# A change to a kernel

A Trainium2 kernel in raw Bass. Each change is traced through the code before it is run; then its result is given, and at the end why.

## The inputs

From the reference program:

~~~python
D_MODEL = 1024
BATCH = 1
SEQ = 256
DEPTH = 1
GLA_HEADS = 4
GLA_DK = 64
GLA_DV = 128
GLA_LOWRANK = 16
GLA_TAU = 16.0
GLA_CHUNK = 64
MOBA_HEADS = 8
MOBA_DH = 64
MOBA_BLOCK = 256
MOBA_TOPK = 3
MOBA_QCHUNK = 128
REL_BUCKETS = 32
REL_MAX_DIST = 128
MEM_LEN = 256
MEM_HEADS = 4
MEM_DH = 128
N_GROUPS = 4
EXPERTS_PER_GROUP = 8
N_EXPERTS = N_GROUPS * EXPERTS_PER_GROUP
TOPK_IN_GROUP = 2
D_EXPERT = 512
MOE_BLOCK = 128
EPS = 1e-6
GLA_QK = GLA_HEADS * GLA_DK
GLA_V = GLA_HEADS * GLA_DV
MOBA_W = MOBA_HEADS * MOBA_DH
MEM_W = MEM_HEADS * MEM_DH
IN_SPLITS = (GLA_QK, GLA_QK, GLA_V, GLA_V, GLA_LOWRANK, MOBA_W, MOBA_W, MOBA_W, D_MODEL, D_MODEL)
D_IN = sum(IN_SPLITS)
SPLIT_POINTS = tuple(sum(IN_SPLITS[:i + 1]) for i in range(len(IN_SPLITS) - 1))
DEPTH_2 = 2
DIFF_HEADS = 4
DIFF_HEAD_DIM = 64
DIFF_WIDTH = DIFF_HEADS * 2 * DIFF_HEAD_DIM
SB_HEADS = 8
SB_HEAD_DIM = 64
SB_WIDTH = SB_HEADS * SB_HEAD_DIM
IN_COLS = 3 * DIFF_WIDTH + 3 * SB_WIDTH + 2 * D_MODEL
def setup_inputs(seed=0):
    out = dict(first_inputs(seed))
    for name, value in second_inputs(seed + 1).items():
        if name != "x":
            out[name + "_2"] = value
    return out
def setup_inputs(seed=0):
    import zlib
    import numpy as np
    out = dict(_drawn_inputs(seed))
    spreads = {}
    factors = {'g_mem': 4.167,
     'g_cross': 3.888,
     'b_gate_2': 8.0,
     'diff_subln_2': 4.814,
     'norm_ffn_2': 3.074,
     'norm_final_2': 8.043,
     'g_moe': 3.242,
     'b_router_group': 8.0,
     'b_router_expert': 3.523}
    for name, (base, spread) in spreads.items():
        noise = np.random.default_rng([zlib.crc32(name.encode()), seed]).standard_normal(out[name].shape)
        drawn = base * np.exp(spread * noise) if base else spread * noise
        out[name] = __import__('jax').numpy.asarray(drawn.astype(out[name].dtype))
    for name, factor in factors.items():
        out[name] = (out[name] * factor).astype(out[name].dtype)
    return out
~~~

## The kernel

This version passes the check below. Parts that the changes do not touch are left out, as marked.

~~~python
import math
from contextlib import ExitStack
import concourse.bass as bass
import numpy as np
from concourse import mybir
F32 = mybir.dt.float32
F32R = mybir.dt.float32r
BF16 = mybir.dt.bfloat16
I32 = mybir.dt.int32
U32 = mybir.dt.uint32
ALU = mybir.AluOpType
ACT = mybir.ActivationFunctionType
AX = mybir.AxisListType.X
P = 128
T = 256
# ... lines 16 to 19 left out
BIG = 1.0e30
# ... lines 21 to 31 left out
CA = dict(ident=(0, 128), later=(128, 128), earlier=(256, 128), ones=(384, 128), m64=(512, 64), iota=(576, 128))
CA_W = 704
CB = dict(cos=(0, 256), sin=(256, 256), causal=(512, 384), strict=(896, 384))
# ... lines 35 to 45 left out
def constants():
# ... lines 47 to 51 left out
    put(0, CA, "ident", np.eye(P))
    put(0, CA, "later", (i[:, None] < i[None, :]).astype(np.float32))
    put(0, CA, "earlier", (i[:, None] > i[None, :]).astype(np.float32))
    put(0, CA, "ones", np.ones((P, P)))
# ... lines 56 to 62 left out
    diag = np.where(i[None, :] <= q, 0.0, -BIG)
    put(CA_W, CB, "causal", np.concatenate([diag, np.zeros((P, P)), diag], 1))
    strict = (i[:, None] < i[None, :]).astype(np.float32)
    put(CA_W, CB, "strict", np.concatenate([strict, np.ones((P, P)), strict], 1))
# ... lines 67 to 73 left out
GATE_HALVES = [[] for _ in range(8)]
for _i in range(12):
    GATE_HALVES[2 * (_i // 3) + (_i % 3 == 2)].append((("ga2", "ga3", "gb0", "gb1", "gb2", "gb3")[_i // 2], _i % 2))
def group_plan():
# ... lines 78 to 82 left out
    for h in range(2, 8):
        g += [("zg2", "zg3", "zm0", "zm1", "zm2", "zm3")[h - 2], f"mt_{h}"]
        if h + 2 < 8:
            g += [f"ms{h + 2}"]
        if h % 2 == 0:
            g += [f"mo{h // 2}"]
    g += [f"pa{i}" for i in range(4)] + [f"pb{i}" for i in range(4)] + [f"ou{i}" for i in range(4)]
    g += ["n_cross", "cq0", "cq1"] + [f"cs{h}" for h in range(4)]
    g += ["ct0", "ct1", "co0", "ct2", "co1", "ct3", "co2", "co3"]
    g += [f"cw{i}" for i in range(4)]
    first = list(g)
    second = []
    for l in range(LAYERS):
        s = ["n_attn", "dq0", "dq1", "dk0", "dk1"] if l else ["dq0", "n_attn", "dq1", "dk0", "dk1"]
        s += ["nr", "dv0", "dv1", "ds0", "de0",
             "sq0", "sq1"] + (["n_final"] if l == 0 else []) + ["dt0", "ds1", "de1", "sk0", "sk1", "do0", "dt1", "ds2", "de2", "sv0", "sv1", "do1",
             "dt2", "ds3", "de3", "bz0", "bz1", "ga0", "do2", "dt3", "ba0", "ga1", "do3"]
# ... lines 100 to 106 stand in the diff
                s += [f"bo{h // 2}"]
        s += [f"pa{i}" for i in range(4)] + [f"pb{i}" for i in range(4)] + [f"ou{i}" for i in range(4)]
        s += ["n_ffn"]
        for j in range(11):
            if l + 1 == LAYERS and j == TURN_AT:
                s += [f"xt{i}" for i in range(4)]
            s += [f"fg{j}", f"fu{j}"]
        s += [f"fo{i}" for i in range(4)]
        second += [n if n == "n_final" else f"{n}.{l}" for n in s]
    plan, use = {}, [0] * 8
    bank = 0
    for name in first:
        plan[name] = (bank, use[bank])
        use[bank] += 1
        bank = (bank + 1) % 8
# ... lines 122 to 136 left out
FIRST_CHUNKS = [("ckv_k", "kc1"), ("ckv_v", "vc1"), ("qk", "qk1"), ("v", "v1"), ("r", "r1"), ("qm", "qm1"),
                ("km", "km1"), ("vm", "vm1"), ("zg0", "zg1"), ("zg1", "zg3"), ("zm0", "zm1"), ("zm1", "zm3"),
                ("proj_gla", "pa3"), ("proj_moba", "pb3"), ("out0", "ou1"), ("out1", "ou3"), ("cq", "cq1"),
                ("co", "cw3")]
LAYER_CHUNKS = ([("dq", "dq1"), ("dk", "dk1"), ("dv", "dv1"), ("sq", "sq1"), ("sk", "sk1"), ("sv", "sv1"),
                 ("ga0", "ga1"), ("ga1", "ga3"), ("gb0", "gb1"), ("gb1", "gb3"), ("proj_diff", "pa3"),
# ... lines 143 to 160 left out
SPLIT_NORMS = ["n_mix", "n_ffn.0", "n_ffn.1"]
APPLIED = ["n_mix", "n_cross", "n_moe", "n_final", "n_ffn.0", "n_ffn.1"]
def build(nc, a, out):
    with ExitStack() as ctx:
        def sb(name, shape, dt=F32):
            return ctx.enter_context(nc.sbuf_tensor(name, shape, dt))
        def sem(name):
            return ctx.enter_context(nc.semaphore(name))
        tail_hn = sb("tail_hn", [P, 4096])
        tail, hn = tail_hn[:, 0:2048], tail_hn[:, 2048:4096].rearrange("p (k n) -> p k n", k=KT)
        xres = sb("xres", [P, KT, T])
        ca = sb("ca", [P, CA_W])
        cb = sb("cb", [P, CB_W])
        gcol = sb("gcol", [P, 128])
        SQ = sb("SQ", [P, 2048])
# ... lines 176 to 181 stand in the diff
                ("G", 6144),
                ("SZ", 4096),
                ("KV", 2048),
                ("ring", RING * 4096)))
            ring = ring[:, :].rearrange("p (s n) -> p s n", s=RING)
        hnr = sb("hnr", [P, 2, KT, T], F32R)
        Gr = sb("Gr", [P, 6144], F32R)
        SKr = sb("SKr", [P, 6144], F32R)
        sb("raw_space", [P, RAW * 4096])
        parts = sb("parts", [P, 4, 4096], F32R)
        ps = [ctx.enter_context(nc.psum_tensor(f"bank{i}", [P, HALF], F32)) for i in range(8)]
        hankel_dram = nc.dram_tensor("hankel_rows", (8, 384), F32, kind="Internal").ap()
        def view(t, at, *dims):
            n = int(np.prod(dims))
            v = t[:, at:at + n]
# ... lines 197 to 204 left out
        ident, later, earlier, ones, m64, iota = (const(ca, CA, n) for n in CA)
        cosT, sinT, causal, strict = (const(cb, CB, n) for n in CB)
# ... lines 207 to 254 left out
        stick = [TMP[:, 384 * i:384 * i + 384] for i in range(4)]
# ... lines 256 to 270 left out
        def small(at, n):
            return view(rt, at, TB, n)
        d4, e4, oh4, same4, nth4, off4 = (small(8 * i, 4) for i in range(6))
        near, near2, same, nth, oh1, oh2 = (small(64 + 64 * i, 32) for i in range(6))
        gm, m1, m2, dm, ex2, pg, w1, w2 = (small(448 + 2 * i, 1) for i in range(8))
        tok_root, mem_tok_root = sm[:, 84:86], sm[:, 86:88]
        lam_s, lam_e, lam, subs = sm[:, 64:68], sm[:, 68:72], sm[:, 72:74], sm[:, 74:75]
        dq, dk, dv = view(G, 0, 4, T), view(G, 1024, 4, T), view(G, 2048, TB, HALF)
        dq_turned, dk_turned = view(tail, 0, 4, T), view(tail, 1024, 4, T)
        attn_root, attn_tok_root = KV[:, 1536:1792], sm[:, 86:88]
        ga, gb = view(hx, 0, KT, T), view(hx, 2048, KT, T)
        bq, bk, bv = view(G, 3072, 4, T), view(G, 4096, 4, T), view(G, 5120, TB, HALF)
        od = dq
        p1 = [KV[:, 384 * i:384 * i + 384] for i in range(2)]
        p2 = [KV[:, 768 + 384 * i:768 + 384 * i + 384] for i in range(2)]
        lbeta = [tail[:, 384 * i:384 * i + 384] for i in range(2)]
# ... lines 287 to 292 stand in the diff
        tail_parts = [parts[:, 2 * (SPLIT.index(f"down3.{LAYERS - 1}") % 2) + which, 0:2048].rearrange("p (k n) -> p k n", k=2)
                      for which in range(2)]
        gain_row = tail_hn[:, 2048:3072]
        sq_sum, sq_mean = sm[:, 88:92], sm[:, 94:96]
        bank_full = [sem(f"bank_full{i}") for i in range(8)]
        bank_free = [sem(f"bank_free{i}") for i in range(8)]
        slot_landed = [sem(f"slot_landed{i}") for i in range(RAW)]
        store_landed = [sem(f"store_landed{i}") for i in range(5)]
        over_landed = [sem(f"over_landed{i}") for i in range(3)]
        tail_landed, const_in, rows_in, mem_in, x_in, bias_in, small_in, router_in, cb_in, lam_in = (
            sem(n) for n in ("tail_landed", "const_in", "rows_in", "mem_in", "x_in", "bias_in", "small_in",
                             "router_in", "cb_in", "lam_in"))
        urow_masked, urow_stored, hankel_in = sem("urow_masked"), sem("urow_stored"), sem("hankel_in")
        high_made, low_made, down_used = sem("high_parts_made"), sem("low_parts_made"), sem("down_chunk_used")
        hn_high, hn_split, z_high, z_split = sem("hn_high"), sem("hn_split"), sem("z_high"), sem("z_split")
        hid_high, hid_split = sem("hid_high"), sem("hid_split")
        first_high, first_split, second_high = sem("first_out_high"), sem("first_out_split"), sem("second_out_high")
        hid_silu, hid_scaled = sem("hid_silu"), sem("hid_scaled")
        last_landed = [sem(f"last_down_landed{i}") for i in range(2)]
        first_landed, weight_ready, weight_root = sem("first_half_landed"), sem("weight_ready"), sem("weight_root")
        xg_ready, xg_high, xg_split = sem("x_by_gain"), sem("x_by_gain_high"), sem("x_by_gain_split")
        dve_chain, act_chain = sem("dve_chain"), sem("act_chain")
        eps_ready, sq_ready, h_ready = sem("eps_ready"), sem("sq_ready"), sem("h_ready")
        gla_softplus, gla_diffs, gla_exps, gla_scaled = (sem(n) for n in ("gla_softplus", "gla_diffs", "gla_exps", "gla_scaled"))
        hsq_ready, og_ready, merged_ready = sem("hsq_ready"), sem("og_ready"), sem("merged_ready")
        logit_ready, exp_ready, prob_ready = sem("logit_ready"), sem("exp_ready"), sem("prob_ready")
        z_sig, rotated = sem("z_sigmoid"), sem("rotated")
        route_diff, route_exp, mask_ready, keys_ready, count_ready = (sem(n) for n in (
            "route_diff", "route_exp", "mask_ready", "keys_ready", "count_ready"))
        sq_added = sem("squares_added")
        first_quarter = sem("first_quarter_split")
        first_mem_landed, mem_high, mem_root_ready = sem("first_mem_half_landed"), sem("mem_high"), sem("mem_root_ready")
        cross_high, cross_split, oc_high = sem("cross_high"), sem("cross_split"), sem("cross_out_high")
        gain_in, x_turned, tail_high, tail_split = sem("gain_in"), sem("x_turned"), sem("tail_high"), sem("tail_split")
        sum_made, mean_made, last_root = sem("sum_made"), sem("mean_made"), sem("last_root_made")
        y_gained, y_first, y_second = sem("y_gained"), sem("y_first_half"), sem("y_second_half")
        sb_low, tables_rounded = sem("sb_low"), sem("tables_rounded")
        still, low_rank_blank = sem("filler_ready"), sem("low_rank_blank")
        turned_in = {n: sem(n + "_turned_in") for n in ("dq", "dk0", "dk1")}
        attn_root_ready = sem("attn_root_ready")
# ... lines 333 to 339 stand in the diff
            moe_sems.append({n: sem(tag + n) for n in (
                "used", "gather_done", "guT_done", "selT_done",
                "gu_a", "gu_d", "silu_made", "sel_made", "selw_made", "xe_out", "hidT_out", "selT_out", "y_out")})
        def b(name):
            return ps[PLAN[name][0]]
        def full(eng, name):
            eng.wait_ge(bank_full[PLAN[name][0]], PLAN[name][1] + 1)
        def room(eng, name):
            if PLAN[name][1]:
                eng.wait_ge(bank_free[PLAN[name][0]], PLAN[name][1])
        def fin(ins, name):
            ins.then_inc(bank_full[PLAN[name][0]], 1)
        def emptied(eng, name):
            eng.wait_ge(bank_free[PLAN[name][0]], PLAN[name][1] + 1)
        def freed(ins, name):
            ins.then_inc(bank_free[PLAN[name][0]], 1)
# ... lines 356 to 366 left out
        def _(sp):
# ... lines 368 to 389 left out
            offs = dict(qk=0, v=512, r=1024, qm=1552, km=2064, vm=2576, zg0=3088, zg1=3600, zm0=4112, zm1=4624)
# ... lines 391 to 465 left out
            for l in range(LAYERS):
                off2 = dict(dq=0, dk=512, dv=1024, sq=1536, sk=2048, sv=2560, ga0=3072, ga1=3584, gb0=4096, gb1=4608)
# ... lines 468 to 499 left out
        def _(pool):
# ... lines 501 to 514 left out
            for l in range(LAYERS):
# ... lines 516 to 521 left out
                for h in range(8):
                    high_part, low_part = rem_parts[h % 2]
                    pool.wait_ge(sb_rem, 8 * l + h + 1)
                    nc.gpsimd.tensor_tensor(low_part, lrem[h % 2], high_part.bitcast(F32), ALU.subtract).then_inc(sb_low, 1)
        @block.tensor
        def _(pe):
# ... lines 528 to 556 left out
            def split_by_turns(chunk, src, names, fresh):
                for name in names:
                    room(pe, name)
                for j in range(4):
# ... lines 561 to 564 left out
                    for mt in range(2 * len(names)):
                        at = T * (mt % 2)
                        for k in (2 * j, 2 * j + 1):
# ... lines 568 to 571 left out
                            for i, (ws, xs) in enumerate(PASSES):
                                m = mm(b(names[mt // 2])[:, at:at + T], part(chunk, ws)[:, k, P * mt:P * mt + P], src[xs][:, k, :],
                                       start=mt % 2 == 0 and k == 0 and i == 0, stop=mt % 2 == 1 and k == KT - 1 and i == 2,
                                       skip_group_check=True)
# ... lines 576 to 600 left out
            def norm_sum(name):
# ... lines 602 to 604 left out
                for k in range(2 if name in ADDED else KT):
                    if name not in ADDED and k % 2 == 0:
                        pe.wait_ge(sq_ready, 4 * NORMS.index(name) + k // 2 + 1)
                    m = mm(b(name)[:, 0:T], ones, SQ[:, T * k:T * k + T], start=k == 0, stop=k == (1 if name in ADDED else KT - 1))
                fin(m, name)
            def to_features(src, names, skip_room=False):
                for j, name in enumerate(names):
                    room(pe, name)
                    for kk in range(2):
                        for tb in range(TB):
                            m = tr(b(name)[:, kk * T + tb * P:kk * T + tb * P + P],
                                   src[:, tb, (2 * j + kk) * P:(2 * j + kk + 1) * P], ident)
# ... lines 617 to 624 left out
            m = tr(b("gains")[:, 0:NROWS], grows, ident[0:NROWS, 0:NROWS])
# ... lines 626 to 637 left out
            def turn_mem_root():
# ... lines 639 to 641 left out
                for tb in range(TB):
                    m = tr(b("mr")[:, P * tb:P * tb + P], mem_root[:, P * tb:P * tb + P], ident)
# ... lines 644 to 673 left out
            def causal_turn(name, p):
                room(pe, name)
                tr(b(name)[:, 0:P], p[:, 0:P], ident)
                tr(b(name)[:, P:T], p[:, P:T], ident)
                m = tr(b(name)[:, T:T + P], p[:, T:T + P], ident)
# ... lines 679 to 686 left out
            for tb in range(TB):
                for t in range(2):
                    m = tr(b("kt")[:, T * tb + P * t:T * tb + P * t + P], ex[2][:, t, P * tb:P * tb + P], ident)
# ... lines 690 to 741 left out
            def head_norm_sum(names, at):
                pe.wait_ge(hsq_ready, at)
                for i, name in enumerate(names):
                    room(pe, name)
                    m = mm(b(name)[:, :], ones, hsq[:, 2 * i:2 * i + 2, :], start=True, stop=True)
# ... lines 747 to 760 left out
            for h in range(2, 8):
                chunk, name = ("zg1", "zm0", "zm1")[(h - 2) // 2], ("zg2", "zg3", "zm0", "zm1", "zm2", "zm3")[h - 2]
# ... lines 763 to 804 left out
            def cross_turn(h):
# ... lines 806 to 808 left out
                for kb in range(2):
                    for tb in range(TB):
                        m = tr(b(name)[:, T * kb + P * tb:T * kb + P * tb + P], cprob[h][:, tb, P * kb:P * kb + P], ident)
# ... lines 812 to 826 left out
            def route_logits(ks):
                for k in ks:
                    pe.wait_ge(h_ready, 8 * APPLIED.index("n_moe") + k + 1)
                    for tb in range(TB):
                        m = mm(b("route")[:, 36 * tb:36 * tb + 36], hn[:, k, P * tb:P * tb + P], wr[:, k, :],
                               start=k == 0 and tb == 0, stop=k == KT - 1, skip_group_check=True)
                return m
            def token_sums(name, ks, first, last):
                for k in ks:
                    for tb in range(TB):
                        m = mm(b(name)[:, tb:tb + 1], SQ[:, T * k + P * tb:T * k + P * tb + P], ones[:, 0:1],
                               start=first and k == ks[0] and tb == 0, stop=last and k == ks[-1], skip_group_check=True)
# ... lines 839 to 842 left out
            for j in range(4):
                name = f"cw{j}"
                room(pe, name)
                for ks in (range(3), (3,)):
                    for half in range(2):
                        for k in ks:
# ... lines 849 to 851 left out
                            for i, (ws, xs) in enumerate(PASSES):
                                m = mm(b(name)[:, T * half:T * half + T], part("co", ws)[:, k, P * (2 * j + half):P * (2 * j + half) + P],
                                       oc_parts[xs][:, k, :], start=half == 0 and k == 0 and i == 0, stop=half == 1 and k == 3 and i == 2,
                                       skip_group_check=True)
# ... lines 856 to 863 left out
            def start_from_residual(tiles):
                for ft in tiles:
                    mm(ps[4 + ft // 2][:, T * (ft % 2):T * (ft % 2) + T], ident, xres[:, ft, :], start=ft % 2 == 0, stop=False,
                       skip_group_check=True)
            for bank in range(4, 8):
                pe.wait_ge(bank_free[bank], BEFORE_EXPERTS[bank])
            for j in range(4):
                name = f"ht{j}"
                room(pe, name)
                for kk in range(4):
                    m = tr(b(name)[:, P * kk:P * kk + P], hn[:, 4 * (j % 2) + kk, P * (j // 2):P * (j // 2) + P], ident)
# ... lines 875 to 879 left out
            mm(b("rank")[:, 0:64], later_b, msk, start=True, stop=False, skip_group_check=True)
            for at in (32, 64):
                mm(b("rank")[:, at:at + 32], ones_b, msk[:, 0:32], start=False, stop=False, skip_group_check=True)
            m = mm(b("rank")[:, 64:96], ones_b, msk[:, 32:64], start=False, stop=True, skip_group_check=True)
# ... lines 884 to 903 left out
            def combine():
                for c in range(4):
                    for half in range(2):
                        r, ft = 64 * half, 4 * half + c
                        m = mm(ps[4 + ft // 2][:, T * (ft % 2):T * (ft % 2) + T], y[r:r + 64, P * c:P * c + P], selT[r:r + 64, :],
                               start=False, stop=False, skip_group_check=True)
                return m
            def turn_weights(s, n):
                pe.wait_ge(s["selw_made"], 4 * n + 4)
                for tb in range(TB):
                    m = tr(ps[3][:, P * tb:P * tb + P], selw[:, tb, :], ident)
                m.then_inc(s["selT_done"], 1)
            def pair(s, n, g, store_of, landed_of, first=False, last=False):
                if last:
                    filler(0, 3, ones, xres[:, 0:2, :])
# ... lines 919 to 992 left out
            for i in range(4):
                m = mm(ps[4 + i][:, 0:1], zero[0:P, 0:P], zero[:, P:P + 1], start=False, stop=True, skip_group_check=True)
                fin(m, f"acc{i}")
            for l in range(LAYERS):
# ... lines 997 to 1008 left out
                for tb in range(TB):
                    m = tr(b("nr" + x)[:, P * tb:P * tb + P], attn_root[:, P * tb:P * tb + P], ident)
# ... lines 1011 to 1034 left out
                split_t("sv" + x, ["sv0" + x, "sv1" + x], z_parts)
                diff_out(1)
                diff_turn(2)
                diff_scores(3)
                def sb_scores(h):
                    name = f"bz{h}{x}"
                    r = 64 * (h % 2)
                    room(pe, name)
                    mm(b(name)[:, 0:T], bk[r:r + 64, h // 2, 0:P], bq[r:r + 64, h // 2, :], start=True, stop=True)
                    m = mm(b(name)[:, T:T + P], bk[r:r + 64, h // 2, P:T], bq[r:r + 64, h // 2, P:T], start=True, stop=True)
                    fin(m, name)
                def sb_after_sum(h):
                    name = f"ba{h}{x}"
                    room(pe, name)
                    pe.wait_ge(tables_rounded, 1)
                    pe.wait_ge(sb_rem, 8 * l + h + 1)
# ... lines 1051 to 1062 stand in the diff
                sb_scores(0)
                sb_scores(1)
                split_tile("ga0" + x, z_parts, "ga0" + x, 0)
                split_tile("ga0" + x, z_parts, "ga0" + x, 1)
                diff_out(2)
                diff_turn(3)
                split_tile("ga0" + x, z_parts, "ga1" + x, 2)
                split_tile("ga0" + x, z_parts, "ga1" + x, 3)
                sb_after_sum(0)
                diff_out(3)
                for h in range(8):
                    if h in (0, 2, 4):
                        sb_scores(h + 2)
                        sb_scores(h + 3)
                    if h in (2, 4, 6):
                        sb_after_sum(h + 1)
                    for i, (name, half) in enumerate(GATE_HALVES[h]):
# ... lines 1080 to 1091 left out
                for j in range(1, 11):
                    if l + 1 == LAYERS and j == TURN_AT:
                        for i in range(4):
                            room(pe, f"xt{i}{x}")
                            for kk in range(4):
                                m = tr(b(f"xt{i}{x}")[:, P * kk:P * kk + P], xres[:, 4 * (i % 2) + kk, P * (i // 2):P * (i // 2) + P], ident)
# ... lines 1098 to 1101 left out
                for c in range(5):
                    for kk in range(4):
# ... lines 1104 to 1107 left out
                        if l + 1 == LAYERS:
                            for tb in range(TB):
                                for i, (xs, ws) in enumerate(PASSES):
                                    for half in range(2):
                                        m = mm(b(f"fo{2 * tb + half}{x}")[:, :], hid_parts[xs][:, f, P * tb:P * tb + P],
                                               part(f"down{c}{x}", ws)[:, kk, HALF * half:HALF * half + HALF],
                                               start=f == 0 and i == 0, stop=False, skip_group_check=True)
                        for mt in range(8 if l + 1 < LAYERS else 0):
                            for i, (ws, xs) in enumerate(PASSES):
                                m = mm(b(f"fo{mt // 2}{x}")[:, T * (mt % 2):T * (mt % 2) + T],
                                       part(f"down{c}{x}", ws)[:, kk, P * mt:P * mt + P], hid_parts[xs][:, f, :],
                                       start=f == 0 and i == 0 and mt % 2 == 0, stop=False, skip_group_check=True)
                    m.then_inc(down_used, 1)
                if l + 1 == LAYERS:
                    pe.wait_ge(tail_split, 1)
                    pe.wait_ge(hid_split, 11 * (l + 1))
                    for i in range(4):
                        tb, half = i // 2, i % 2
                        for kk in range(2):
                            for xs, ws in PASSES:
                                m = mm(b(f"fo{i}{x}")[:, :], hid_parts[xs][:, 20 + kk, P * tb:P * tb + P],
                                       tail_parts[ws][:, kk, HALF * half:HALF * half + HALF],
                                       start=False, stop=kk == 1 and (xs, ws) == PASSES[2], skip_group_check=True)
# ... lines 1131 to 1134 left out
                for mt in range(8):
                    for kk in range(2):
                        m = mm(b(f"fo{mt // 2}{x}")[:, T * (mt % 2):T * (mt % 2) + T], tail_w[:, kk, P * mt:P * mt + P],
                               hid_raw[10 % 3][:, kk, :], start=False, stop=kk == 1, skip_group_check=True)
# ... lines 1139 to 1141 left out
        def _(act):
# ... lines 1143 to 1273 left out
            for h in range(2, 8):
# ... lines 1275 to 1279 left out
                take(("zg2", "zg3", "zm0", "zm1", "zm2", "zm3")[h - 2], two(z1, h) if h < 4 else two(z2, h - 4))
                if h == 2:
                    high("zm0", [1])
                if h in (3, 4):
                    high("zm1", [h - 3])
# ... lines 1285 to 1381 left out
            for l in range(LAYERS):
# ... lines 1383 to 1406 left out
                def sb_exps(h):
                    for i in (h, h + 1):
                        full(act, f"bz{i}{x}")
                        last = A(stick[i % 4], b(f"bz{i}{x}")[:, 0:384], ACT.Abs, scale=64 ** -0.5)
                    link(last)
                    for i in (h, h + 1):
                        last = A(stick[i % 4], stick[i % 4], ACT.Exp, scale=-1.0)
                    link(last)
                def sb_softplus(h):
                    for i in (h, h + 1):
                        if i > 1:
                            act.wait_ge(sb_exp, 8 * l + i - 1)
                        A(lbeta[i % 2], b(f"bz{i}{x}")[:, 0:384], ACT.Relu, scale=-(64 ** -0.5))
                        A(stick[i % 4], stick[i % 4], ACT.Ln, bias=1.0).then_inc(sb_logs, 1)
                def sb_weights(h):
                    emptied(act, f"ba{h}{x}")
                    A(stick[h % 4], lbeta[h % 2], ACT.Exp).then_inc(sb_exp, 1)
# ... lines 1424 to 1444 left out
                high("ga1" + x, [0])
                high("ga1" + x, [1])
# ... lines 1447 to 1519 left out
        def _(dve):
# ... lines 1521 to 1536 left out
            def residual(names, at=0):
                for j, name in enumerate(names, at):
                    full(dve, name)
                    freed(v.tensor_tensor(two(xres, j), src_of(name, two(xres, j)), two(xres, j), ALU.add), name)
# ... lines 1541 to 1552 left out
            def add_squares(name, j):
# ... lines 1554 to 1559 left out
                v.tensor_tensor(SQ[:, 0:512], SQ[:, 512 * j:512 * j + 512], SQ[:, 0:512], ALU.add).then_inc(sq_added, 1)
# ... lines 1561 to 1565 left out
            def low(chunk, halves=(0, 1), beside=False):
                r = SPLIT.index(chunk)
                for i in halves:
                    if not beside:
                        dve.wait_ge(high_made, 2 * r + i + 1)
                    at = slice(2048 * i, 2048 * i + 2048)
                    v.tensor_tensor(parts[:, 2 * (r % 2) + 1, at], ring[:, CHUNK[chunk][0], at],
                                    parts[:, 2 * (r % 2), at].bitcast(F32), ALU.subtract).then_inc(low_made, 1)
# ... lines 1574 to 1577 left out
            v.memset(urow, -BIG).then_inc(urow_masked, 1)
# ... lines 1579 to 1604 left out
            low("ckv_k", [1])
# ... lines 1606 to 1611 left out
            low("ckv_v")
# ... lines 1613 to 1621 left out
            low("qk", [0])
# ... lines 1623 to 1627 left out
            low("qk", [1])
            low("v")
            full(dve, "alr")
            freed(v.tensor_copy(alr, b("alr")[:, 0:T]), "alr")
            low("r")
# ... lines 1633 to 1635 left out
            for t in range(2):
                last = v.tensor_scalar(za[:, t, :], b("alpha")[:, T * t:T * t + T], gain("b_alpha", t), None, ALU.add)
            freed(last, "alpha")
            low("qm")
            dve.wait_ge(gla_softplus, 1)
            link(v.scalar_tensor_tensor(t1, za, 0.0, t1, ALU.min, ALU.subtract))
            for t in range(2):
                for n in range(4):
                    last = v.tensor_tensor_scan(bcum[:, t, 64 * n:64 * n + 64], ones[:, 0:64], t1[:, t, 64 * n:64 * n + 64],
                                                0.0, ALU.mult, ALU.add)
# ... lines 1646 to 1650 left out
            low("km")
            low("vm")
# ... lines 1653 to 1663 left out
            low("zg0")
# ... lines 1665 to 1675 left out
            def moba_logits(h):
                p = prob[h % 2]
                full(dve, f"ms{h}")
                v.scalar_tensor_tensor(p[:, 0:P], b(f"ms{h}")[:, 0:P], 64 ** -0.5, bias[:, h, P:T], ALU.mult, ALU.add)
                freed(v.scalar_tensor_tensor(p[:, P:384], b(f"ms{h}")[:, P:384], 64 ** -0.5, bias[:, h, :], ALU.mult, ALU.add), f"ms{h}")
# ... lines 1681 to 1701 left out
            for hp in range(2):
                last = v.scalar_tensor_tensor(states[:, 1, hp, :], states[:, 0, hp, :], decay[:, hp, 1:2],
                                              b("ko")[:, P * hp:P * hp + P], ALU.mult, ALU.add)
            freed(last, "ko")
            emptied(dve, "ko")
            for hp in range(2):
                last = v.scalar_tensor_tensor(states[:, 2, hp, :], states[:, 1, hp, :], decay[:, hp, 2:3],
                                              b("ke")[:, T + P * hp:T + P * hp + P], ALU.mult, ALU.add)
            freed(last, "ke")
            moba_norm(1)
            low("zg1")
# ... lines 1713 to 1717 left out
            for e, name in enumerate(("ie", "io")):
                full(dve, name)
                o2 = og[:, e:4:2, 64:T]
                freed(v.tensor_tensor(o2, b(name)[:, :].rearrange("p (a c) -> p a c", c=T)[:, :, 64:T], o2, ALU.add), name)
# ... lines 1722 to 1729 left out
                for i in range(2):
                    dve.wait_ge(first_high, 2 * n + i + 1)
                    v.tensor_tensor(two(first_parts[1], i), two(o, i), two(first_parts[0], i).bitcast(F32), ALU.subtract).then_inc(first_split, 1)
            def second_lows(name, n, i):
                dve.wait_ge(second_high, 4 * n + i + 1)
                freed(v.tensor_tensor(second_parts[1][:, i, :], b(name)[:, 0:T], second_parts[0][:, i, :].bitcast(F32), ALU.subtract), name)
            head_squares(og)
            full(dve, "mt_0")
            moba_logits(2)
            full(dve, "mt_1")
            moba_logits(3)
            for h in range(2, 8):
                moba_norm(h)
                if h % 2 == 0:
                    second_lows(f"mo{h // 2 - 1}", 0, h // 2 - 1)
# ... lines 1745 to 1750 stand in the diff
                    link(last)
# ... lines 1752 to 1758 stand in the diff
            second_lows("mo3", 0, 3)
            def xg_low(l, j):
                dve.wait_ge(xg_high, 4 * l + j + 1)
                v.tensor_tensor(two(z_parts[1], j), two(hn, j), two(z_parts[0], j).bitcast(F32), ALU.subtract).then_inc(xg_split, 1)
            def z_low(n, j):
                dve.wait_ge(z_high, 4 * n + j + 1)
                v.tensor_tensor(two(z_parts[1], j), two(ga if n else z1, j), two(z_parts[0], j).bitcast(F32), ALU.subtract).then_inc(z_split, 1)
            def cross_low(j):
                dve.wait_ge(cross_high, j + 1)
                v.tensor_tensor(two(hn_parts[1], j), two(hn, j), two(hn_parts[0], j).bitcast(F32), ALU.subtract).then_inc(cross_split, 1)
            def merge(x, n):
                za_, zb_ = (ga, gb) if n else (z1, z2)
                for z, names, c in ((za_, "pa", 2 * n + 1), (zb_, "pb", 2 * n + 2)):
                    dve.wait_ge(z_sig, c)
                    for j in range(4):
                        name = f"{names}{j}{x}"
                        if names == "pb" and j == 0:
                            low("out0" + x, [0])
                        full(dve, name)
                        freed(v.tensor_tensor(two(z, j), src_of(name, two(z, j)), two(z, j), ALU.mult), name)
                        if names == "pa" and j < 2:
                            low(("proj_sb" if x else "proj_moba") + x, [j])
                        if names == "pb":
                            emptied(dve, name)
                            v.tensor_tensor(two(za_, j), two(za_, j), two(zb_, j), ALU.add).then_inc(merged_ready, 1)
                            if j == 0:
                                low("out0" + x, [1])
# ... lines 1786 to 1791 left out
                low("out1" + x)
                for j in range(4):
                    residual([f"ou{j}{x}"], j)
                    emptied(dve, f"ou{j}{x}")
                    if not x:
# ... lines 1797 to 1801 left out
                        if j in (1, 2):
                            low("cq", [j - 1])
                    else:
# ... lines 1805 to 1809 left out
                        if j == 1:
                            low("ffn0" + x)
# ... lines 1812 to 1816 left out
            low("co")
# ... lines 1818 to 1847 left out
            v.tensor_copy(later_b, later)
# ... lines 1849 to 1854 left out
            for j in range(4):
# ... lines 1856 to 1858 left out
                if j in (1, 2):
                    dve.wait_ge(sq_ready, 4 * NORMS.index("n_moe") + j + 1)
                    v.tensor_tensor(SQ[:, 0:512], SQ[:, 512 * j:512 * j + 512], SQ[:, 0:512], ALU.add).then_inc(sq_summed, 1)
                    dve.wait_ge(sq_summed, j)
            for u in range(2):
                v.tensor_tensor(halves[:, SLOTS * u:SLOTS * u + SLOTS], ident[:, 2 * SLOTS * u:2 * SLOTS * u + SLOTS],
                                ident[:, 2 * SLOTS * u + SLOTS:2 * SLOTS * u + 2 * SLOTS], ALU.add)
# ... lines 1866 to 1872 left out
            for tb in range(TB):
                last = v.scalar_tensor_tensor(lg[:, tb, :], b("route")[:, 36 * tb:36 * tb + 36], tok_root[:, tb:tb + 1], brow,
                                              ALU.mult, ALU.add)
# ... lines 1876 to 1881 left out
            def first_of(dst, value, top, n, eq, count, resets):
                link(v.tensor_tensor(eq, value, bc(top, n), ALU.is_equal))
                link(v.tensor_tensor_scan(flat(count), resets, flat(eq), 0.0, ALU.mult, ALU.add))
# ... lines 1885 to 1889 left out
            link(v.tensor_scalar(off4, oh4, -1.0, BIG, ALU.add, ALU.mult))
            for tb in range(TB):
                last = v.tensor_tensor(near[:, tb, :].rearrange("p (g e) -> p g e", g=4),
                                       lg[:, tb, 4:36].rearrange("p (g e) -> p g e", g=4),
                                       off4[:, tb, :].rearrange("p (g a) -> p g a", a=1).to_broadcast([P, 4, 8]), ALU.add)
# ... lines 1895 to 1897 left out
            link(v.scalar_tensor_tensor(near2, oh1, -BIG, near, ALU.mult, ALU.add))
# ... lines 1899 to 1901 left out
            v.tensor_tensor(msk, flat(oh1), flat(oh2), ALU.add).then_inc(mask_ready, 1)
            dve.wait_ge(mask_ready, 1)
            full(dve, "rank")
            v.scalar_tensor_tensor(key[:, :, 0:NE], b("rank")[:, 0:64].rearrange("p (a c) -> p a c", c=NE), 1.0,
                                   msk.rearrange("p (a c) -> p a c", c=NE), ALU.add, ALU.mult).then_inc(keys_ready, 1)
# ... lines 1907 to 1938 left out
            link(v.tensor_scalar(dm, ex2, 1.0, None, ALU.add))
# ... lines 1940 to 1944 left out
            v.tensor_tensor(wgt, near, near2, ALU.add).then_inc(count_ready, 1)
# ... lines 1946 to 1949 left out
            with dve.If(most > SLOTS):
                o = moe_sems[1]
                v.memset(sm[:, 1:2], 0.0).then_inc(o["y_out"], 1)
                with dve.Fori(0, OVER_PASSES) as q:
                    dve.wait_ge(passed, q + 1)
                    v.memset(selT, 0.0).then_inc(blank, 1)
                    v.tensor_scalar(iota, iota, float(SLOTS), None, ALU.add).then_inc(iota_moved, 1)
# ... lines 1957 to 1962 left out
            low("dq.0", [0], beside=True)
# ... lines 1964 to 1970 left out
            low("dq.0", [1])
# ... lines 1972 to 1980 left out
            low("dk.0")
            for l in range(LAYERS):
# ... lines 1983 to 1985 left out
                if l:
                    for j in range(4):
                        residual([f"fo{j}.0"], j)
                        emptied(dve, f"fo{j}.0")
                        gain_apply("norm_attn_2", 8 * l, j, xg_ready)
                        if j:
                            xg_low(l, j - 1)
                    xg_low(l, 3)
                    for j in range(1, 4):
                        add_squares(name, j)
                    low("dk" + x)
                emptied(dve, name)
                v.reciprocal(attn_root, attn_root).then_inc(attn_root_ready, 1)
                dve.wait_ge(attn_root_ready, l + 1)
                by_attn = over_tiles(attn_root)
                take_scaled("dq0" + x, two(dq, 0), by_attn)
                take_scaled("dq1" + x, two(dq, 1), by_attn)
                low("dv" + x)
# ... lines 2004 to 2010 stand in the diff
                dve.wait_ge(cb_in, 16)
                def rotate(t, turned, j):
                    tt = two(t, j)
                    tmp = TMP[:, 512 * j:512 * j + 512].rearrange("p (a b) -> p a b", b=T)
                    v.tensor_tensor(tmp, two(turned, j), over_tiles(sinT), ALU.mult)
                    link(v.tensor_tensor(tt, tt, over_tiles(cosT), ALU.mult))
                    v.tensor_tensor(tt, tt, tmp, ALU.add).then_inc(rotated, 1)
                take_scaled("dk0" + x, two(dk, 0), by_attn)
                take_scaled("dk1" + x, two(dk, 1), by_attn)
                dve.wait_ge(turned_in["dq"], 64 * (l + 1))
                rotate(dq, dq_turned, 0)
                rotate(dq, dq_turned, 1)
                dve.wait_ge(turned_in["dk0"], 64 * (l + 1))
                rotate(dk, dk_turned, 0)
                dve.wait_ge(turned_in["dk1"], 64 * (l + 1))
                rotate(dk, dk_turned, 1)
                low("sq" + x)
# ... lines 2028 to 2031 left out
                def diff_logits(h):
                    for j, (p, name) in enumerate(((p1[h % 2], f"ds{h}{x}"), (p2[h % 2], f"de{h}{x}"))):
                        full(dve, name)
                        freed(v.scalar_tensor_tensor(p, b(name)[:, 0:384], 64 ** -0.5, causal, ALU.mult, ALU.add), name)
# ... lines 2036 to 2051 left out
                    full(dve, f"do{h}{x}")
                    freed(v.tensor_copy(od[:, h, :], b(f"do{h}{x}")[:, 0:T]), f"do{h}{x}")
                def diagonals(t):
                    return t.rearrange("p (a c) -> p a c", c=P)[:, 0:3:2, :]
                def sb_logs_of(h):
                    name = f"bz{h}{x}"
                    dve.wait_ge(sb_logs, 8 * l + h + 1)
                    lb, lr = lbeta[h % 2], lrem[h % 2]
                    link(v.scalar_tensor_tensor(lb, lb, -1.0, stick[h % 4], ALU.mult, ALU.subtract))
                    freed(v.scalar_tensor_tensor(lr, b(name)[:, 0:384], -(64 ** -0.5), lb, ALU.mult, ALU.add), name)
                    emptied(dve, name)
                    link(v.tensor_tensor(diagonals(lr), diagonals(lr), diagonals(strict), ALU.mult))
                    if h < 2:
                        full(dve, f"dt{2 + h}{x}")
                    v.tensor_copy(rem_parts[h % 2][0], lr).then_inc(sb_rem, 1)
                def sb_add(h):
# ... lines 2068 to 2076 stand in the diff
                            take_scaled(name + x, two(ga if name[1] == "a" else gb, int(name[2])), by_attn)
                def final_apply(ks):
                    for k in ks if l == 0 else ():
                        v.scalar_tensor_tensor(xres[:, k, :], xres[:, k, :], gain("g_final", k), final_root,
                                               ALU.mult, ALU.mult).then_inc(h_ready, 1)
                diff_logits(0)
                diff_norm(0)
                low("sk" + x)
                take_scaled("sq0" + x, two(bq, 0), by_attn)
                take_scaled("sq1" + x, two(bq, 1), by_attn)
                diff_logits(1)
                if l == 0:
                    emptied(dve, "n_final")
                    link(v.reciprocal(final_root, final_root))
                diff_norm(1)
                low("sv" + x)
                take_scaled("sk0" + x, two(bk, 0), by_attn)
                take_do(0)
                take_scaled("sk1" + x, two(bk, 1), by_attn)
                full(dve, "dt0" + x)
                diff_logits(2)
                final_apply(range(4))
                diff_norm(2)
                low("ga0" + x)
                take_do(1)
                full(dve, "dt1" + x)
                diff_logits(3)
                final_apply(range(4, KT))
                diff_norm(3)
                sb_logs_of(0)
                take_scaled("ga0" + x, two(ga, 0), by_attn)
# ... lines 2108 to 2116 stand in the diff
                head_squares(od)
# ... lines 2118 to 2126 stand in the diff
                        head_apply(od, ["dn0" + x, "dn1" + x], 0, subs)
# ... lines 2128 to 2133 stand in the diff
                        last = head_apply(od, ["dn0" + x, "dn1" + x], h - 3, subs)
                    if h == 6:
                        last.then_inc(og_ready, 1)
                    if h in (2, 3):
                        low("gb1" + x, [h - 2])
                    if h >= 6:
                        low("proj_diff" + x, [h - 6])
                first_lows(l + 1, od)
                gates_of(6)
                gates_of(7)
                second_lows("bo3" + x, l + 1, 3)
                merge(x, l + 1)
                hn_low("n_ffn" + x, 3)
                add_squares("n_ffn" + x, 3)
                low("ffn1" + x)
# ... lines 2149 to 2151 left out
                for j in range(11):
# ... lines 2153 to 2159 left out
                    low(SPLIT[SPLIT.index(f"ffn{j}{x}") + 2])
                for c in range(5 if l + 1 < LAYERS else 3):
                    if c < 4:
                        low(SPLIT[SPLIT.index(f"down{c}{x}") + 2])
            dve.wait_ge(tail_high, 1)
            v.tensor_tensor(tail_parts[1], tail_w, tail_parts[0].bitcast(F32), ALU.subtract).then_inc(tail_split, 1)
            def last_residual(i):
# ... lines 2167 to 2169 left out
                freed(v.tensor_tensor(at, b(name)[:, :], at, ALU.add), name)
# ... lines 2171 to 2173 left out
            def last_mean(tb):
                dve.wait_ge(sum_made, 2 * tb + 1)
                v.tensor_scalar(sq_mean[:, tb:tb + 1], sq_sum[:, 2 * tb:2 * tb + 1], 1.0 / D, EPS, ALU.mult, ALU.add).then_inc(mean_made, 1)
# ... lines 2177 to 2219 left out
~~~

## The check

Each version is built for the chip and then run in the instruction-level simulator with its race detector on. The run must end, and the outputs must be finite and agree with the reference within bounds. A version can fail by a data race, a semaphore race, a deadlock, NaN or inf, wrong values, a read of memory that it has not written, or a refusal by the build. The simulator fills memory that was never written with NaN and refuses most reads of bytes that still belong to an earlier tile.

## Change 1, to the kernel above

~~~diff
--- before.py
+++ after.py
@@ -100,7 +100,7 @@
         for h in range(8):
             if h in (0, 2, 4):
                 s += [f"bz{h + 2}", f"bz{h + 3}"]
-            s += [f"ba{h + 1}"] * (h in (2, 4, 6)) + [name for name, half in GATE_HALVES[h] if half == 0] + [f"ba{h + 1}"] * (h in (0, 1, 3, 5))
+            s += [f"ba{h + 1}"] * (h < 7) + [name for name, half in GATE_HALVES[h] if half == 0]
             if h == 0:
                 s += ["dn0", "dn1"]
             if h % 2 == 0:
@@ -176,6 +176,7 @@
         TMP = sb("TMP", [P, 1536])
         sm = sb("sm", [P, 96])
         cnt = sb("cnt", [P, 1], I32)
+        below = sb("below", [P, 256], F32R)
         with ExitStack() as over:
             hx, G, SZ, KV, ring = (over.enter_context(nc.sbuf_tensor(n, [P, w], F32)) for n, w in (
                 ("hx", 4096),
@@ -287,6 +288,7 @@
         lrem = [tail[:, 768 + 384 * i:768 + 384 * i + 384] for i in range(2)]
         lamt = view(KV, 1536, LAYERS * 4, 64)
         rem_parts = [(SKr[:, 4096 + 384 * i:4096 + 384 * i + 384], SKr[:, 4864 + 384 * i:4864 + 384 * i + 384]) for i in range(2)]
+        ident_r, below_r = below[:, 0:128], below[:, 128:256]
         earlier_r, ones_r = SKr[:, 5888:6016], SKr[:, 6016:6144]
         y_out = view(G, 0, TB, D)
         x_last = xres[:, :, :].rearrange("p k n -> p (k n)")
@@ -333,7 +335,7 @@
         gathered_half, first_half_out = sem("first_gather_half"), sem("first_half_out")
         sq_summed, tok_root_ready, masks_made = sem("sq_summed"), sem("tok_root_ready"), sem("masks_made")
         blank, passed, iota_moved = sem("blank"), sem("passed"), sem("iota_moved")
-        sb_logs, sb_rem, sb_exp, sb_prob = (sem(n) for n in ("sb_logs", "sb_rem", "sb_exp", "sb_prob"))
+        sb_logs, sb_rem, sb_exp = (sem(n) for n in ("sb_logs", "sb_rem", "sb_exp"))
         lam_sums, lam_exps, out_done = sem("lam_sums"), sem("lam_exps"), sem("out_done")
         moe_sems = []
         for tag in ("", "over_"):
@@ -1051,12 +1053,14 @@
                     pe.wait_ge(sb_low, 8 * l + h + 1)
                     for i, lr in enumerate(rem_parts[h % 2]):
                         mm(b(name)[:, 0:384], earlier_r, lr, start=i == 0, stop=False, skip_group_check=True)
-                        m = mm(b(name)[:, P:T], ones_r, lr[:, T:T + P], start=False, stop=i == 1, skip_group_check=True)
+                        mm(b(name)[:, P:T], ones_r, lr[:, T:T + P], start=False, stop=False, skip_group_check=True)
+                    mm(b(name)[:, 0:P], ident_r, below_r, start=False, stop=False, skip_group_check=True)
+                    m = mm(b(name)[:, T:T + P], ident_r, below_r, start=False, stop=True, skip_group_check=True)
                     fin(m, name)
                 def sb_out(h):
                     if h % 2 == 0:
                         room(pe, f"bo{h // 2}{x}")
-                    pe.wait_ge(sb_prob, 8 * l + h + 1)
+                    pe.wait_ge(sb_exp, 8 * l + h + 1)
                     causal_out(f"bo{h // 2}{x}", stick[h % 4], bv, 64 * h, 64, 64 * (h % 2), h % 2 == 1)
                 for name in ("sq0", "sq1", "sk0", "sk1", "sv1"):
                     emptied(pe, name + x)
@@ -1745,6 +1749,8 @@
                 if h + 2 < 8:
                     full(dve, f"mt_{h}")
                     moba_logits(h + 2)
+                if h == 5:
+                    low("zm1", [1])
                 if h < 6:
                     last = head_apply(og, ["gn0", "gn1"], h - 2, gain("g_gla_head", h - 2))
                 if h == 5:
@@ -1752,7 +1758,7 @@
                     emptied(dve, "r0")
                     emptied(dve, "r1")
                     v.tensor_tensor(og, og, rg, ALU.mult).then_inc(og_ready, 1)
-                if h < 6:
+                if h < 5:
                     low("zm0" if h < 4 else "zm1", [h % 2])
             low("proj_gla")
             first_lows(0, og)
@@ -2004,7 +2010,9 @@
                 if l == 0:
                     dve.wait_ge(lam_exps, 1)
                     v.tensor_copy(earlier_r, earlier)
-                    v.tensor_copy(ones_r, ones).then_inc(tables_rounded, 1)
+                    v.tensor_copy(ones_r, ones)
+                    v.tensor_copy(ident_r, ident)
+                    v.tensor_scalar(below_r, strict[:, 0:P], -1.0, BIG, ALU.add, ALU.mult).then_inc(tables_rounded, 1)
                 link(v.tensor_tensor(lam[:, l:l + 1], lam_e[:, 2 * l:2 * l + 1], lam_e[:, 2 * l + 1:2 * l + 2], ALU.subtract))
                 link(v.tensor_scalar(lam[:, l:l + 1], lam[:, l:l + 1], lam_init, None, ALU.add))
                 link(v.tensor_scalar(subs, gain("diff_subln_2", l), 1.0 - lam_init, None, ALU.mult))
@@ -2068,9 +2076,6 @@
                     name = f"ba{h}{x}"
                     full(dve, name)
                     freed(v.tensor_tensor(lbeta[h % 2], b(name)[:, 0:384], lbeta[h % 2], ALU.add), name)
-                def sb_mask(h):
-                    dve.wait_ge(sb_exp, 8 * l + h + 1)
-                    v.tensor_tensor(diagonals(stick[h % 4]), diagonals(stick[h % 4]), diagonals(strict), ALU.mult).then_inc(sb_prob, 1)
                 def gates_of(h):
                     for name, half in GATE_HALVES[h]:
                         if half:
@@ -2108,9 +2113,8 @@
                 take_do(2)
                 low("ga1" + x, [0])
                 sb_logs_of(1)
+                low("ga1" + x, [1])
                 sb_add(0)
-                sb_mask(0)
-                low("ga1" + x, [1])
                 take_scaled("ga1" + x, two(ga, 1), by_attn)
                 take_do(3)
                 emptied(dve, "do3" + x)
@@ -2118,9 +2122,6 @@
                 for h in range(8):
                     if h < 7:
                         sb_add(h + 1)
-                        if h:
-                            gates_of(h - 1)
-                        sb_mask(h + 1)
                     if h in (2, 4, 6):
                         second_lows(f"bo{h // 2 - 1}{x}", l + 1, h // 2 - 1)
                     if h == 2:
@@ -2128,6 +2129,8 @@
                     if h in (0, 2, 4):
                         sb_logs_of(h + 2)
                         sb_logs_of(h + 3)
+                    if h < 6:
+                        gates_of(h)
                     if h < 2:
                         low("gb0" + x, [h])
                     if h in (4, 5, 6):
~~~

### Trace

1. Hunks in order.
   - Plan: `ba{h+1}` now precedes the first-half gate names for every h < 7. This swaps ba1/ga2, ba2/ga3 and ba6/gb2.
   - `below`: new SBUF tensor [P,256] F32R, viewed as `ident_r` and `below_r`.
   - `sb_prob` is removed.
   - `sb_after_sum`: two more matmuls add `below_r` to columns 0:128 and 256:384. `stop` moves to the last one.
   - `sb_out` waits on `sb_exp`.
   - `low("zm1", [1])` moves ahead of `head_apply` at h == 5.
   - Table block: copies of `ident` and of (strict-1)*BIG are added. `tables_rounded` moves to the last.
   - `sb_mask` is deleted with its calls and its `sb_exp` waits.
   - `low("ga1", [1])` moves ahead of `sb_add(0)`.
   - `gates_of(h)` moves into trip h, behind the `sb_logs_of` calls, for h < 6.

2. Do the swapped plan names deadlock? The PE lines printed for the loop do not change, and lines 1080-1091, which should hold `sb_after_sum` for h in 0, 1, 3, 5, are left out. The allocator for the second half is also left out, so round robin is taken as in the first half. Numbering bz0 = 0 gives bz2 8, bz3 9, ba1 10, ga2 11, dn0 12, dn1 13, bo0 14, ba2 15, ga3 16, bz4 17, bz5 18, ba3 19, gb0 20, bo1 21, ba4 22, bz6 23, bz7 24, ba5 25, gb1 26, bo2 27, ba6 28, gb2 29.
   - ga3 needs bz2 freed: `sb_logs_of(2)`, DVE trip 0.
   - bz5 needs ba1: `sb_add(1)`, trip 0.
   - ba3 needs ga2: `gates_of(0)`, now in trip 0, and PE issues ga2 in its own trip 0.
   - bz7 needs ga3: `gates_of(2)`, trip 2, against PE trip 4.
   - ba6 needs gb0: `gates_of(3)`, trip 3, against PE trip 5.
   - gb2 needs bo1: `second_lows` in DVE trip 4.

   The swapped neighbours never share a bank, and no cycle appears.

3. Space. Bytes per partition before the aliased region: tail_hn 16384, xres 8192, ca 2816, cb 5120 (1280 columns from the printed table), gcol 512, SQ 8192, TMP 6144, sm 384, cnt 4. The sum is 47748. hx+G+SZ+KV is 65536, and hnr+Gr+SKr covers the same 65536 after the inner stack closes. parts is 65536. With RAW = 2, raw_space is 32768. The total before is 211588; with `below` at 1024 it is 212612, against about 212,800 (about 208 KiB). That leaves about 200 bytes, a little less if `cnt` is padded to 32. RAW itself is on a line left out, so the printed lines show no overflow but cannot settle the sum. `below` sits before both alias groups and shifts them equally.

4. Is the mask arithmetic right? `strict[:, 0:P]` is 1 where key < query. (1-1)*BIG = 0 and (0-1)*BIG = -1e30. identity.T @ below is below itself, and 0 times -1e30 is 0. Columns 0:128 and 256:384 are the two diagonal blocks that `diagonals` selects. `start` is set only on the first matmul of the bank, so later ones accumulate. After `sb_add` the value is about -1e30, finite, and Exp gives 0. This matches the deleted multiply by `strict`.

5. Operands. `ident_r` and `below_r` are F32R, like `earlier_r`, both at partition 0 with 128 columns. Their DVE writers are an SBUF copy and a two-op scalar form with one tensor input. PE waits `tables_rounded` >= 1, and the increment sits on the last of the four writes. The Trainium skill's VectorE page says a held instruction waits for earlier ones, but warns that the pipeline flush is no visibility fence. The passing version already put its increment only on the second of two independent writes, so the pattern is not new, though that alone does not establish an order. The DVE queue is strict FIFO, which is what the pattern leans on.

6. What does the new table read use? `v.tensor_scalar(below_r, strict[:, 0:P], -1.0, BIG, ...)` reads `strict`. By `cosT, sinT, causal, strict = (const(cb, CB, n) for n in CB)` those bytes are cb columns 896:1024. The other three table copies read `earlier`, `ones` and `ident`, all in `ca`, a different tensor. `cb` has its own semaphore, `cb_in`. The printed DVE wait `dve.wait_ge(cb_in, 16)` stands after this block and after the three `lam` links, just before `rotate`, whose `sinT` and `cosT` come from cb. The new read is therefore ahead of that wait.

7. Is another wait enough? The block's own wait is `dve.wait_ge(lam_exps, 1)`, which belongs to exponentials of the lambda sums, whose data has its own `lam_in`. Earlier printed DVE code uses `ones`, `ident`, `later`, `gain`, `bias` and `iota`, none of them in cb. GLA has `m64` in ca and MoBA has `bias`, so neither needs `causal` or `strict`. Landing of the `lam_in` DMA proves nothing about cb: the Trainium skill's DMA page says completion is not FIFO per issuing engine and that only the full increment shows the data landed. An unseen `cb_in` wait in the omitted DVE lines, or through ACT, would close this, but the printed lines show none. The read is unordered with the DMA write of cb. If the DMA is late, the bytes may also be stale, but the missing order exists whatever the timing.

8. Waits lost with `sb_mask`. DVE no longer observes `sb_exp` there. `sb_logs_of(h+2)` rewrites `lbeta[h%2]` only after `sb_logs`, which follows ACT's wait `sb_exp >= 8l+i-1`. For i = 2 that is 8l+1, so the Exp of head 0 is done. `lrem` and `rem_parts` of heads h and h+1 are free once `sb_add(h+1)` has passed `full`, since PE waited on `sb_low` and read them first.

9. `sb_out(h)` waits `sb_exp` 8l+h+1, and `sb_weights(h)` increments once per head after writing `stick[h % 4]`. DVE no longer writes that buffer after the Exp. PE reads the final bytes.

10. Could the early `low("ga1", [1])` deadlock? ACT has `high("ga1" + x, [0])` and `[1]` on adjacent lines. The old DVE waited on half 0 before `sb_add(0)`, so `sb_weights(0)` has to follow half 0, hence follow both. No cycle.

11. `low("zm1", [1])` at h == 5 needs ACT's h == 4 `high`. `moba_logits(7)` is already issued ahead of it in DVE trip 5. For h = 2, 3, 4 the lows are zm0/0, zm0/1 and zm1/0, so each half is made once.

12. Weighing. Mask values, banks and handshakes hold as far as printed. The one fault is the read of `strict` before the `cb_in` wait, which lacks an order on every schedule and is met in layer 0, before any new matmul. The forecast is a data race between the cb load and the VectorE read. An unprinted earlier wait is the main way it could be wrong.

Verdict before the run: it fails with a data race (chance of passing: 17 in 100).

### Result

The version failed with a data race.

~~~text
RaceCondition: Single-core race (core 0)
READ(cb) without proper synchronization with prior op WRITE(cb) that updates cb_in to 16, but this READ only waited on cb_in >= 0. The prior op is SDMA packets on SWDGE queue 0 (qPoolDynamic) engines 0,1,2,3,4,5,6,7,8,9,10,11,12,13,14,15 (#3 on engine 0).
Prior Instruction I-529 :  PL DMACopy wait:S[bank_full0]>=16 out=[dt.float32@cb_set:[[1280, 128], [1, 1280]]] in=[dt.float32@in_consts_set+704:[[2496, 128], [1, 1280]]] queue=qPoolDynamic mode=Copy oob_is_err=True cce_op=AluOpType.bypass single_packet=False ant_dge_precooked=False  update:S[cb_in]+=16
Current Instruction I-13496 : DVE TensorScalarPtr out=[dt.float32r@below_set+128:[[256, 128], [1, 128]]] in=[dt.float32@cb_set+896:[[1280, 128], [1, 128]], -1, 1000000000000000000000000000000] op0=AluOpType.add reverse0=False op1=AluOpType.mult reverse1=False apply_transpose=False is_tensor_scalar_addr=False is_scalar_tensor_tensor=False is_tensor_tensor_scan=False negate_second_output=False  update:S[tables_rounded]++1
~~~

## Trying a fix

Steps 6 and 7 already name this fault: the `READ(cb)` at `cb_set+896` is `strict[:, 0:P]`, read by the `below_r` write that increments `tables_rounded`, with `cb_in >= 0` observed. One repair is to have `cb_in` at 16 before that line.

~~~diff
--- before.py
+++ after.py
@@ -2013,4 +2013,5 @@
                     v.tensor_copy(ones_r, ones)
                     v.tensor_copy(ident_r, ident)
+                    dve.wait_ge(cb_in, 16)
                     v.tensor_scalar(below_r, strict[:, 0:P], -1.0, BIG, ALU.add, ALU.mult).then_inc(tables_rounded, 1)
                 link(v.tensor_tensor(lam[:, l:l + 1], lam_e[:, 2 * l:2 * l + 1], lam_e[:, 2 * l + 1:2 * l + 2], ALU.subtract))
~~~

The wait orders the read of `strict` after the whole cb load. DVE already waits for the same count a few lines later, and PE first needs `tables_rounded` in `sb_after_sum`, so a new deadlock is unlikely. No space is added. The remaining risk is a fault of the change that this race hid: the removed `sb_prob` handshake, the moved gate calls, or the bank order of the left-out PE lines. Chance of passing: 85 in 100.

The patched version passed the check.

The run confirms that the wait closes the race and that no second fault or deadlock shows in the simulator; the patched version was not run on a chip. It cures the fault and keeps all of the change. It gives up a little freedom: in layer 0 the `below_r` write and the three `lam` lines after it now stand behind the cb load, and the later `cb_in` wait adds nothing there.

## Why change 1 failed

The deciding rule is on the Trainium skill's DMA page: a DMA's data is known to have landed once the full increment of its semaphore has arrived, and this read had only waited on `cb_in` >= 0. Before the change, the first printed VectorE reads of the table loaded into `cb` under `cb_in` were those in `rotate`, behind `dve.wait_ge(cb_in, 16)`, and the older table copies read `ca`.

On a chip nothing orders the two either: a late DMA would leave stale bytes in `below_r`, used for both layers. The load is issued earlier, so a wrong result there is possible rather than certain (not run).

The trace in hindsight. Steps 6 and 7 decided it, and they hold. The message settles step 7's doubt about an unseen wait or a route through ACT.

The sums of step 3 recount: 47748 + 65536 + 65536 + 32768 = 211588, plus 1024 is 212612, about 200 below the limit of about 212,800. The patched version keeps `below` and passes, so the space doubt of step 3 is settled.

Step 2 rested on the unseen allocator and PE lines, step 3 on an assumed RAW; the pass of the patched version shows no deadlock there. It is also consistent with steps 4, 5 and 8 to 11 in the simulator, though no run tested those hunks alone.

To carry over. When a new table is derived from a loaded constant, find which tensor and which DMA semaphore its source belongs to, and check that the new line is ordered after the full count of that semaphore, by this engine's own wait or by a chain from another engine that waited on it; a neighbouring copy may read a different load.
